# A change to a kernel

A Trainium2 kernel in raw Bass. Each change is traced through the code before it is run; then its result is given, and at the end why.

## The inputs

From the reference program:

~~~python
D_MODEL = 1024
BATCH = 1
SEQ = 1024
DEPTH = 1
GLA_HEADS = 4
GLA_DK = D_MODEL // 16
GLA_DV = D_MODEL // 8
GLA_RANK = 16
GLA_GATE_NORM = 16.0
ML_HEADS = 4
ML_DK = D_MODEL // 16
ML_DV = D_MODEL // 8
ML_CONV = 4
S5_GROUP = 16
S5_WIDTH = D_MODEL // 2
S5_GROUPS = S5_WIDTH // S5_GROUP
S5_STATE = 64
S5_DT_MIN = 0.001
S5_DT_MAX = 0.1
CHUNK = 64
FFN_HIDDEN = ((8 * D_MODEL + 767) // 768) * 256
N_BRANCH = 3
RMS_EPS = 1e-6
IN_SIZES = (
    GLA_HEADS * GLA_DK,
    GLA_HEADS * GLA_DK,
    GLA_HEADS * GLA_DV,
    GLA_RANK,
    GLA_HEADS * GLA_DV,
    ML_HEADS * ML_DK,
    ML_HEADS * ML_DK,
    ML_HEADS * ML_DV,
    ML_HEADS,
    ML_HEADS,
    ML_HEADS * ML_DV,
    S5_WIDTH,
    N_BRANCH * D_MODEL,
)
IN_DIM = sum(IN_SIZES)
DEPTH_2 = 2
MEM_LEN = 256
HEAD_DIM = 64
N_MIX_HEADS = D_MODEL // HEAD_DIM
N_MEM_HEADS = 4
N_TOK_HEADS = N_MIX_HEADS - N_MEM_HEADS
TOK_WIDTH = N_TOK_HEADS * HEAD_DIM
MEM_WIDTH = N_MEM_HEADS * HEAD_DIM
Q_LORA = 384
def setup_inputs(seed=0):
    out = dict(first_inputs(seed))
    for name, value in second_inputs(seed + 1).items():
        if name != "x":
            out[name + "_2"] = value
    return out
def setup_inputs(seed=0):
    import zlib
    import numpy as np
    out = dict(_drawn_inputs(seed))
    spreads = {}
    factors = {'ml_conv_b': 6.677,
     'ml_i_b': 7.322,
     's5_lam_re': 200.0,
     's5_glu_b': 8.0,
     'branch_gate_b': 8.0,
     'mla_q_norm_2': 8.0,
     'mla_kv_norm_2': 8.0,
     'lru_conv_b_2': 20.096,
     'lru_b_rgate_2': 64.0,
     'lru_b_igate_2': 56.961,
     'ln_g_2': 40.268,
     'ln_b_2': 21.52}
    for name, (base, spread) in spreads.items():
        noise = np.random.default_rng([zlib.crc32(name.encode()), seed]).standard_normal(out[name].shape)
        drawn = base * np.exp(spread * noise) if base else spread * noise
        out[name] = jnp.asarray(drawn.astype(out[name].dtype))
    for name, factor in factors.items():
        out[name] = (out[name] * factor).astype(out[name].dtype)
    return out
~~~

## The kernel

This version passes the check below. Parts that the changes do not touch are left out, as marked.

~~~python
import math
from contextlib import ExitStack
import numpy as np
import concourse.bass as bass
from concourse import mybir
F32 = mybir.dt.float32
F32R = mybir.dt.float32r
I32 = mybir.dt.int32
ACT = mybir.ActivationFunctionType
ALU = mybir.AluOpType
AX = mybir.AxisListType
P = 128
D = 1024
T = 1024
DT = D // P
HALF = 512
CH = T // P
RING = 4
# ... lines 19 to 24 left out
HEADS = 4
DK = 64
FFN = 2816
FT = FFN // P
# ... lines 29 to 32 left out
EPS = 1e-6
ALPHA = 4.0 ** 0.25
# ... lines 35 to 39 left out
    at = 0
# ... lines 41 to 52 left out
    at = 0
# ... lines 54 to 60 left out
    def __init__(self, sem, n=0):
        self.sem, self.n = sem, n
    def at(self, k):
        return self.sem, self.n + k
class Link:
    def __init__(self, eng, count):
        self.eng, self.count, self.k, self.i, self.per = eng, count, 0, None, 0
# ... lines 68 to 80 left out
class Part:
    def __init__(self, sp=None, pe=None, act=None, dve=None, pool=None):
        self.sp, self.pe, self.act, self.dve, self.pool = sp, pe, act, dve, pool
        self.left = ()
# ... lines 85 to 90 left out
        at = next(first[2], None)
# ... lines 92 to 100 left out
def build(nc, a):
    ctx = ExitStack()
    with ctx:
        names = {}
        spans = []
        def sb_in(scope, name, shape, dt=F32, high=False):
# ... lines 107 to 126 left out
        def split_in(scope, name, n, cols=T, high=False):
# ... lines 128 to 131 left out
        def sem_again(name):
            return spare.pop(0) if spare else sem(name)
# ... lines 134 to 136 left out
        ps = ctx.enter_context(nc.psum_tensor("ps", [P, 8, HALF], F32))
        pair = [ps[:, 2 * p:2 * p + 2, :].rearrange("p a n -> p (a n)") for p in range(4)]
# ... lines 139 to 152 left out
        ident, ones = C("ident"), C("ones")
# ... lines 154 to 158 left out
        dve_free = sem("dve_free")
# ... lines 160 to 343 left out
        def token_major(chunks, cols, kt, lhs, dest, aside=None, aside_act=None):
# ... lines 345 to 401 left out
            def on_act(act, link):
                for n in slots:
                    yield 0.2
                    round_slot(act, None, n, 0)
            def on_pool(pool, link):
                for n in slots:
                    yield 1.4
                    rest_of_slot(pool, None, n, 0)
# ... lines 410 to 470 left out
        def dense(at, nm, kt, rhs, plan, emit, banks, pace=1.0, store=None, jobs=None, needs=None, due=None,
                  keep=0):
# ... lines 473 to 561 left out
            def on_pool(pool, link):
                for sl in range(slots - keep):
                    yield time_of[slot_at[sl]] + 1.4
                    rest_of_slot(pool, None, s0 + sl + RING, slots)
# ... lines 566 to 581 left out
        def dense_tokens(at, lhs, dest, banks, pace=1.0, store=None):
# ... lines 583 to 630 left out
            def on_pool(pool, link):
                for sl in range(RING):
                    yield slot_time(sl) + 1.4
                    rest_of_slot(pool, None, s0 + sl + RING, RING)
# ... lines 635 to 649 left out
        def statistic(at, total, ready, banks, width, dg, st, root=True):
# ... lines 651 to 672 left out
            def diagonal():
                nc.vector.tensor_tensor(dg, ident.unsqueeze(1).broadcast_to([P, chunks, P]),
                                        st[:, 1].unsqueeze(2).broadcast_to([P, chunks, P]), ALU.mult
                                        ).then_inc(half_diag.sem, 1)
# ... lines 677 to 689 left out
            def on_act(act, link):
                yield at + 1.8
                act.wait_ge(half_stat.sem, ss)
                nc.scalar.activation(st[:, 1], st[:, 0], ACT.Sqrt).then_inc(half_root.sem, 1)
# ... lines 694 to 696 left out
        tokens = lambda h: slice(h * HALF, (h + 1) * HALF)
        LATE_HALVES = [(u, (0, 1)) for u in range(4)] + [(u, (h,)) for h in range(2) for u in range(4, 8)]
        EARLY_HALVES = [(u, (h,)) for h in range(2) for u in range(4)]
        def split_block(n, src, parts, mul=None, func=None):
# ... lines 701 to 796 left out
                def on_act(act, link):
                    yield 0.0
                    act.wait_ge(loaded.sem, 32)
                    nc.scalar.activation(act0[:], V("c", 0, 8), ACT.Silu).then_inc(silu_s.sem, 1)
                    yield S(ADA_SLOTS)
                    act.wait_ge(pe_done.sem, base + ADA_SLOTS)
                    nc.scalar.activation(act0[:, 1:2], act0[:, 1:2], ACT.Copy).then_inc(act_free.sem, 8)
# ... lines 804 to 836 left out
                def on_act(act, link):
                    for n in range(RING):
                        yield at(n) + 8.0
                        round_slot(act, None, n, 0)
                def on_pool(pool, link):
                    for n in range(RING):
                        yield at(n) + 9.5
                        rest_of_slot(pool, None, n, 0)
# ... lines 845 to 891 left out
                def on_act(act, link):
                    for t in range(8):
                        yield A + 1.7 * t + 0.9
                        act.wait_ge(scaled_s.sem, 8 * h + t + 1)
                        nc.scalar.activation(H[0][:, t, cols], x0[:, t, cols], ACT.Identity, bias=mod[:, t:t + 1]
                                             ).then_inc(hi_s.sem, 1)
# ... lines 898 to 998 left out
                def on_pool(pool, link):
                    for n in range(8):
                        yield kv_at + (n + 1) * step + 1.8
                        rest_of_slot(pool, None, n + RING, 0)
# ... lines 1003 to 1064 left out
        def gate_to_memory(at, b, outbox, banks, pace, keep=0):
# ... lines 1066 to 1071 left out
        def merge_part(at, n, b, parts, scope, outbox, banks, pace=1.0, split_to=None, jobs=None, needs=None):
# ... lines 1073 to 1456 left out
                    def diagonal(h):
                        if h >= 2:
                            dve.wait_ge(spread_t.sem, h - 1)
                        nc.vector.tensor_tensor(dg[:, h % 2], ident.unsqueeze(1).broadcast_to([P, CH, P]),
                                                st[:, 1, h * CH:(h + 1) * CH].unsqueeze(2).broadcast_to([P, CH, P]),
                                                ALU.mult).then_inc(diag_s.sem, 1)
# ... lines 1463 to 1504 left out
                def on_act(act, link):
                    for m in range(4):
                        yield gate.end * (m + 1) / 4 + 3.5
                        act.wait_ge(gated_s.sem, m + 1)
                        nc.scalar.activation(YP[0][:, m], Y[:, m], ACT.Copy).then_inc(hi_s.sem, 1)
# ... lines 1510 to 1533 left out
                def on_act(act, link):
                    for m, (out, *_) in enumerate(conv_places):
                        yield times[m] + 8.0
                        act.wait_ge(conv_s.sem, m + 1)
                        nc.scalar.activation(out, out, ACT.Silu).then_inc(silu_s.sem, 1)
# ... lines 1539 to 1598 left out
            c_powers, taps_done, taps_ready = sem("s5_c_powers"), sem("s5_taps_done"), sem("s5_taps_ready")
# ... lines 1600 to 1864 left out
        with ExitStack() as scope:
# ... lines 1866 to 1911 left out
                def on_act(act, link):
                    for t in range(4):
                        yield 0.5 + 3.0 * t
                        nc.scalar.activation(by_block(Y[:, t]), by_step(u_[:, t]), ACT.Gelu_apprx_tanh).then_inc(gelu_s.sem, 1)
                        act.wait_ge(*gelu_s.at(t + 1))
                        nc.scalar.activation(YP[0][:, t], Y[:, t], ACT.Copy).then_inc(hi_s.sem, 1)
# ... lines 1918 to 1920 left out
                def on_dve(dve, link):
                    for t in (0, 2):
                        yield 3.6 + 3.0 * t
                        rest(dve, nc.vector, t, lo_dve)
                def on_pool(pool, link):
                    for t in (1, 3):
                        yield 3.6 + 3.0 * t
                        rest(pool, nc.gpsimd, t, lo_pool)
# ... lines 1929 to 1938 left out
                def on_dve(dve, link):
                    for h in range(2):
                        for u in range(4):
                            yield end(u, h) + 1.2
                            dve.wait_ge(free["act"].sem, glu.freed_half[(u, h)])
                            nc.vector.tensor_tensor(Y[:, u, tokens(h)], Y[:, u, tokens(h)], sig[:, u], ALU.mult
                                                    ).then_inc(gated_s.sem, 1)
                        yield from rest(dve, nc.vector, h, 0, lo2_dve)
                def on_act(act, link):
                    for h in range(2):
                        for u in range(4):
                            yield end(3, h) + 1.0 + 0.7 * u
                            act.wait_ge(*gated_s.at(4 * h + u + 1))
                            nc.scalar.activation(YP[0][:, u, tokens(h)], Y[:, u, tokens(h)], ACT.Copy).then_inc(hi2_s.sem, 1)
# ... lines 1953 to 1958 left out
                def on_pool(pool, link):
                    for h in range(2):
                        yield from rest(pool, nc.gpsimd, h, 1, lo2_pool)
# ... lines 1962 to 1964 left out
            def memory():
# ... lines 1966 to 1982 left out
                def on_pe(pe):
# ... lines 1984 to 2024 left out
                    def inverses(t):
                        for h in heads:
                            yield INV(t) + 7.5 + 2.0 * h
                            bank = 4 if t == 0 else (5, 4, 0, 1)[h]
# ... lines 2029 to 2117 left out
                def on_pool(pool, link):
# ... lines 2119 to 2130 left out
                def on_dve(dve, link):
# ... lines 2132 to 2202 left out
                    def inverse(t):
# ... lines 2204 to 2212 left out
                        for h in heads:
                            yield INV(t) + 8.2 + 2.0 * h
                            bank = 4 if t == 0 else (5, 4, 0, 1)[h]
# ... lines 2216 to 2236 left out
                def on_act(act, link):
                    for t in range(4):
                        yield -8.0 + 1.1 * t
                        nc.scalar.activation(YP[0][:, t], Y[:, t], ACT.Copy).then_inc(hi_s.sem, 1)
# ... lines 2241 to 2259 left out
        with ExitStack() as scope:
            x1, x0 = (sb_in(scope, name, [P, DT, T]) for name in ("mixed", "x0_again"))
            sq = sb_in(scope, "mix_sq", [P, 2, T])
            total = sb_in(scope, "mix_total", [P, T])[:]
            dg = sb_in(scope, "mix_diag", [P, 2, HALF // P, P])
            st = sb_in(scope, "half_stat", [P, 4, 2, HALF // P])
            tmp = sb_in(scope, "half_scaled", [P, 4, HALF])
            x0_s, sq_s, acc_s = sem_again("x0_loaded"), sem_again("mix_squares"), sem_again("mix_sums")
            app_s, res_s, sq2_s, acc2_s = sem_again("mix_scaled"), sem_again("mix_added"), sem_again("mix_squares2"), sem_again("mix_sums2")
            scaled_s, biased_s, hi_s, lo_dve_s, lo_pool_s = (sem_again("ffn_scaled"), sem_again("ffn_biased"), sem_again("ffn_hi"),
                                                             sem_again("ffn_lo_dve"), sem_again("ffn_lo_pool"))
            place = {job: n for n, job in enumerate(LATE_HALVES)}
            def emit(e, link, m, cols, tile, src):
                hs = (0, 1) if m < 4 else (cols.start // HALF,)
# ... lines 2274 to 2279 left out
            def sums(dve, link):
# ... lines 2281 to 2288 left out
            ends = [mixed.job_end[(7, (h,))] for h in range(2)]
            parts = [mixed, Part(dve=sums)]
            H_AT = [ends[0] + 30.5, ends[1] + 33.5]
            def residual(h, ready):
                A = ends[h] + 9.0
# ... lines 2294 to 2321 left out
                def on_pool(pool, link):
                    for t in range(1, 8, 2):
                        yield A + 1.7 * t + 0.8
                        pool.wait_ge(*app_s.at(8 * h + t + 1))
                        pool.wait_ge(*res_s.at(8 * h + t))
                        pool.wait_ge(*x0_s.at(16))
                        nc.gpsimd.tensor_tensor(x1[:, t, cols], x1[:, t, cols], x0[:, t, cols], ALU.add
                                                ).then_inc(res_s.sem, 1)
                def on_act(act, link):
                    for t in range(8):
                        yield A + 1.7 * t + 1.8
                        act.wait_ge(*res_s.at(8 * h + t + 1))
                        if t >= 3:
                            act.wait_ge(*acc2_s.at(7 * h + t - 2))
                        nc.scalar.activation(sq[:, t % 2, cols] if t else total[:, cols], x1[:, t, cols], ACT.Square
                                             ).then_inc(sq2_s.sem, 1)
                return Part(on_sp, None, on_act, on_dve, on_pool)
            def normed(h, ready):
                A = H_AT[h]
# ... lines 2341 to 2374 left out
                def on_pool(pool, link):
                    for t in range(1, 8, 2):
                        yield A + 1.1 * t + 2.0
                        n = 8 * h + t
                        pool.wait_ge(*hi_s.at(n + 1))
                        nc.gpsimd.tensor_tensor(H[1][:, t, cols], tmp[:, n % 4], H[0][:, t, cols].bitcast(F32),
                                                ALU.subtract).then_inc(lo_pool_s.sem, 1)
# ... lines 2382 to 2406 left out
        with ExitStack() as scope:
# ... lines 2408 to 2420 left out
            pre_s, silu_s, up_s, made_s = (sem_again("ffn_gates"), sem_again("ffn_silu"), sem_again("ffn_up"),
# ... lines 2422 to 2454 left out
            def differences():
# ... lines 2456 to 2480 left out
                def on_act(act, link):
                    for t in range(4):
                        yield TA(t) + 5.5
                        act.wait_ge(*diff_s.at(t + 1))
                        for i in (0, 3, 1, 2):
                            nc.scalar.activation(turned[i][0][:, t], quarter[:, SLOT_OF[i]], ACT.Copy).then_inc(t_hi.sem, 1)
                def on_pool(pool, link):
                    for t in range(4):
                        for n, i in ((2, 1), (3, 2)):
                            yield TA(t) + 7.5 + n
                            pool.wait_ge(*t_hi.at(4 * t + n + 1))
                            nc.gpsimd.tensor_tensor(turned[i][1][:, t], quarter[:, SLOT_OF[i]],
                                                    turned[i][0][:, t].bitcast(F32), ALU.subtract
                                                    ).then_inc(t_lo_pool.sem, 1)
                return Part(None, None, on_act, on_dve, on_pool)
            def products():
                into = (0, 1, 3, 0, 3, 0, 2)
                begins = (True, True, True, False, False, False, True)
                MOVING = (("h", 0, 0), ("h", 1, 0), ("t", 0), ("t", 1), ("h", 1, 1), ("t", 2), ("t", 3))
                def moving_of(j, k):
                    what = MOVING[j]
# ... lines 2502 to 2504 left out
                def on_pe(pe):
# ... lines 2506 to 2573 left out
                def on_pool(pool, link):
# ... lines 2575 to 2585 left out
                def on_dve(dve, link):
                    tt = nc.vector.tensor_tensor
                    def sums():
# ... lines 2589 to 2601 left out
                    def results():
                        for g in range(WINO):
                            bank = lambda b: ps[:, 4 * (g % 2) + b]
# ... lines 2605 to 2660 left out
        with ExitStack() as scope:
            X2 = sb_in(scope, "x2", [P, DT, T])
            hs = tuple(sb_in(scope, f"hid_{part}", [P, RING, HALF], F32R) for part in ("hi", "lo"))
            x1r = sb_in(scope, "x1_ring", [P, 4, HALF])
            sq = sb_in(scope, "ffn_sq", [P, 2, HALF])
            total = sb_in(scope, "ffn_total", [P, T])
            dg = sb_in(scope, "ffn_diag", [P, 2, HALF // P, P])
            st = sb_in(scope, "ffn_stat", [P, 2, 2, HALF // P])
            split_s, hid_s, sq_s, acc_s = (sem_again("hid_hi"), sem_again("hid_split"), sem_again("ffn_squares"),
                                           sem_again("ffn_sums"))
            app_s, res_s, hi_s, lo_dve_s, lo_pool_s = (
# ... lines 2672 to 2674 left out
            chunks = [(h, k) for h in range(2) for k in range(0, FT, 2)]
# ... lines 2676 to 2680 left out
            ends = [done_at((2 * h + 2) * FT - 1) for h in range(2)]
# ... lines 2682 to 2687 left out
            def passes():
                def on_pe(pe):
# ... lines 2690 to 2736 left out
                def on_dve(dve, link):
# ... lines 2738 to 2743 left out
                    def sums():
# ... lines 2745 to 2757 left out
                def on_pool(pool, link):
                    for j in range(1, len(steps), 2):
                        yield done_at(j) + 1.5
                        rest_of_slot(pool, None, s0 + j // 2 + RING, 2 * FT)
# ... lines 2762 to 2773 left out
            def residual(h, A, ready, bank):
# ... lines 2775 to 2789 left out
                def on_dve(dve, link):
                    for t in range(10):
# ... lines 2792 to 2805 left out
                        if t >= 2 and t % 2 == 0:
                            dve.wait_ge(*hi_s.at(n - 1))
                            nc.vector.tensor_tensor(H[1][:, t - 2, cols], X2[:, t - 2, cols],
                                                    H[0][:, t - 2, cols].bitcast(F32), ALU.subtract
                                                    ).then_inc(lo_dve_s.sem, 1)
                def on_pool(pool, link):
                    for t in range(1, 10):
                        n = 8 * h + t
                        yield A + 1.7 * t + 0.8
                        if t % 2:
# ... lines 2816 to 2821 left out
                            if t >= 3:
                                pool.wait_ge(*hi_s.at(n - 1))
                                nc.gpsimd.tensor_tensor(H[1][:, t - 2, cols], X2[:, t - 2, cols],
                                                        H[0][:, t - 2, cols].bitcast(F32), ALU.subtract
                                                        ).then_inc(lo_pool_s.sem, 1)
                def on_act(act, link):
                    for t in range(8):
                        yield A + 1.7 * t + 2.2
                        act.wait_ge(*res_s.at(8 * h + t + 1))
                        nc.scalar.activation(H[0][:, t, cols], X2[:, t, cols], ACT.Copy).then_inc(hi_s.sem, 1)
# ... lines 2832 to 2834 left out
            for h in range(2):
                bank = 4 * (1 - h)
                mean = statistic(ends[h] + 6.0, total[:, tokens(h)], [acc_s.at(7 * h + 7)], (bank,), D, dg[:, h], st[:, h])
# ... lines 2838 to 2865 left out
        def attention(iters, U, dq, keys_n, scale, q_of, k_of, v_of, out_of, sfx, rounded, project=None, gating=None):
# ... lines 2867 to 2916 left out
            with ExitStack() as scope:
# ... lines 2918 to 2933 left out
                with nc.Block() as block:
# ... lines 2935 to 2941 left out
                    if causal:
                        @block.sync
                        def _(sp):
# ... lines 2945 to 2948 left out
                            def to_row(u):
                                if u >= 2:
                                    sp.wait_ge(*row_in.at(16 * (u - 1)))
                                sp.wait_ge(dve_free.sem, b_e["dve"] + after["dve"][at[("R", u, 0)]])
# ... lines 2953 to 2977 left out
                    def _(pe):
                        def body(i):
# ... lines 2980 to 3028 left out
                            def to_rows(u):
                                evacuated("dve", ("A", u, CH - 1))
                                nc.tensor.matmul(pair_of(("R", u, 0))[0:CH, 0:P], mx[:, u % 2], ident, start=True,
                                                 stop=True).then_inc(pe_done.sem, 1)
                            for kind, u in seq:
# ... lines 3034 to 3043 left out
                                elif kind == "R":
                                    evacuated("dve", ("A", u, 1))
                                    o = pair_of(("R", u, 0))
                                    for c in range(CH):
                                        mm = nc.tensor.matmul(o[dq:dq + 1, c * P:(c + 1) * P], mx[:, u % 2, c:c + 1],
                                                              ident, start=True, stop=True)
                                    mm.then_inc(pe_done.sem, 1)
                                if kind == "S":
# ... lines 3052 to 3055 left out
                                    mine = [n for n, st in enumerate(steps) if st[0] == u]
                                    for n in mine:
# ... lines 3058 to 3065 left out
                                        if diag:
                                            mm = nc.tensor.matmul(ps[:, 4 + n % 2, 0:P], ident, C("mask_kq"),
# ... lines 3068 to 3081 left out
                    def _(act):
                        def take_part(i, part, u):
                            j = at[(part, u, 0)]
                            act.wait_ge(pe_done.sem, val(i, J, base + j + 1))
                            project.take(part, u, pair[j % 2]).then_inc(act_free.sem, 1)
                        def body(i):
                            for kind, u in seq:
# ... lines 3089 to 3094 left out
                                if kind == "S":
                                    for n, (u2, t, s) in enumerate(steps):
                                        if u2 != u:
                                            continue
# ... lines 3099 to 3113 left out
                    def _(dve):
                        link = Link(dve, dve_own)
                        def take_maxima(i, u, b):
                            j = at[("A", u, b)]
                            dve.wait_ge(pe_done.sem, val(i, J, base + j + 1))
                            if causal:
                                ins = nc.vector.tensor_reduce(mx[:, u % 2, b:b + 1], pair[j % 2][:, 0:(b + 1) * P],
                                                              AX.X, ALU.max)
                            else:
                                ins = nc.vector.tensor_reduce(mx[:, u % 2, 4 * b:4 * b + 4],
                                                              pair[j % 2].rearrange("p (j k) -> p j k", k=MEM),
                                                              AX.X, ALU.max)
                            ins.then_inc(dve_free.sem, 1)
                        def normalise(i, u, t):
                            mine = slice(64 * (u % 2), 64 * (u % 2) + 64)
                            other = slice(64 - 64 * (u % 2), 128 - 64 * (u % 2))
                            dve.wait_ge(pe_o.sem, val(i, len(steps), b_o + step_at[(u, t, last(t))] + 1))
                            link(nc.vector.reciprocal(rec[mine], ps[other, 6 + t]))
# ... lines 3132 to 3134 left out
                        def body(i):
# ... lines 3136 to 3138 left out
                            for kind, u in seq:
                                if kind == "P":
# ... lines 3141 to 3143 left out
                                    nc.vector.tensor_tensor(q_, pair[j % 2][64:96], rot[64:96], ALU.mult)
                                    link(nc.vector.tensor_tensor(t_b[64:96], pair[j % 2][96:128], rot[96:128], ALU.mult))
                                    link(nc.vector.tensor_tensor(q_, q_, t_b[64:96], ALU.add))
                                    nc.vector.tensor_copy(rounded(u)[0][64:96], q_).then_inc(dve_free.sem, 1)
                                    dve.wait_ge(dve_free.sem, val(i, after["dve"][-1], b_e["dve"] + after["dve"][j]))
# ... lines 3149 to 3151 left out
                                if kind == "R":
                                    j = at[("R", u, 0)]
                                    dve.wait_ge(pe_done.sem, val(i, J, base + j + 1))
                                    if causal:
                                        if u >= 2:
                                            dve.wait_ge(*row_s.at(16 * (u - 1)))
                                        nc.vector.tensor_scalar(neg[:, u % 2], pair[j % 2][0:CH, 0:P], -1.0, None, ALU.mult
                                                                ).then_inc(dve_free.sem, 1)
                                    else:
                                        nc.vector.tensor_scalar(q_of(u)[dq:dq + 1], pair[j % 2][dq:dq + 1], -1.0, None,
                                                                ALU.mult).then_inc(dve_free.sem, 1)
# ... lines 3163 to 3180 left out
            dve_free.n += after["dve"][-1] * iters
# ... lines 3182 to 3217 left out
                            if pairs:
                                nc.vector.tensor_copy(qm[0:64, u], pairs[64:128, u // 2])
                over([(k_in, 16), (v_in, 16)])
                if pairs:
                    pairs_scope.close()
                attention(1, MEM_HEADS, 64, MEM, 0.125, lambda u: qm[:, u], lambda u: km[:, u],
                          lambda u, s: vm[:, s, u],
                          lambda i, u: Z[64 * (u % 2):64 * (u % 2) + 64, 6 + u // 2], f"_m{layer}",
                          lambda u: (qr[:, u], kr[:, u]))
# ... lines 3227 to 3283 stand in the diff
                    for t in range(8):
                        yield A + 1.3 * t + 3.0
                        sp.wait_ge(*biased_s.at(8 * h + t + 1))
                        sp.dma_start(kept[:, t, cols], x[:, t, cols]).then_inc(stored.sem, 16)
                def on_dve(dve, link):
                    for t in range(10):
                        yield A + 1.3 * t
                        n = 8 * h + t
# ... lines 3292 to 3297 stand in the diff
                                    dve.wait_ge(*hi_s.at(n - 3))
                            nc.vector.scalar_tensor_tensor(tmp[:, n % 4], x[:, t, cols], V("ln_g", 8 * layer + t),
                                                           ps[:, bank], ALU.mult, ALU.mult).then_inc(scaled_s.sem, 1)
                        if split and t >= 2 and t % 2 == 0:
                            dve.wait_ge(*hi_s.at(n - 1))
                            nc.vector.tensor_tensor(split[1][:, t - 2, cols], x[:, t - 2, cols],
                                                    split[0][:, t - 2, cols].bitcast(F32), ALU.subtract
                                                    ).then_inc(lo_dve_s.sem, 1)
                def on_act(act, link):
                    for t in range(8):
                        yield A + 1.3 * t + 0.9
                        n = 8 * h + t
                        act.wait_ge(*scaled_s.at(n + 1))
                        nc.scalar.activation(x[:, t, cols], tmp[:, n % 4], ACT.Identity, bias=V("ln_b", 8 * layer + t)
                                             ).then_inc(biased_s.sem, 1)
                        if split:
                            act.wait_ge(*biased_s.at(n + 1))
                            nc.scalar.activation(split[0][:, t, cols], x[:, t, cols], ACT.Copy).then_inc(hi_s.sem, 1)
                def on_pool(pool, link):
                    for t in range(1, 8, 2):
                        yield A + 1.3 * t + 2.4
                        pool.wait_ge(*hi_s.at(8 * h + t + 1))
# ... lines 3320 to 3338 stand in the diff
            def on_dve(dve, link):
                for n, m in enumerate(tiles):
                    yield -4.0 + 2.0 * n
                    nc.vector.tensor_tensor(z[:, m], z[:, m], g(m), ALU.mult).then_inc(gated_s.sem, 1)
                for n, m in enumerate(tiles):
                    yield -1.0 + 1.0 * n
                    dve.wait_ge(*hi_s.at(first + n + 1))
                    nc.vector.tensor_tensor(lo[:, m], z[:, m], hi[:, m].bitcast(F32), ALU.subtract).then_inc(lo_s.sem, 1)
            def on_act(act, link):
                for n, m in enumerate(tiles):
                    yield -2.5 + 2.0 * n
                    act.wait_ge(*gated_s.at(first + n + 1))
                    nc.scalar.activation(hi[:, m], z[:, m], ACT.Copy).then_inc(hi_s.sem, 1)
            return Part(None, None, on_act, on_dve)
        up = slice(64, 128)
# ... lines 3354 to 3363 left out
        with ExitStack() as scope:
# ... lines 3365 to 3397 left out
            with ExitStack() as s2:
# ... lines 3399 to 3402 left out
                sq = sb_in(s3, "latent_sq", [P, T])
                sq_at = spans[-1][0]
                total = sb_in(s3, "latent_total", [P, T])
                total_at = spans[-1][0]
                dg = sb_in(s3, "latent_diag", [P, CH, P])
                dg_at = spans[-1][0]
                st = sb_in(s3, "latent_stat", [P, 2, CH])
# ... lines 3410 to 3412 left out
                sq_s, acc_s, app_s, hi_s, lo_s, roped = (sem_again("latent_squares"), sem_again("latent_sums"),
# ... lines 3414 to 3430 left out
                closing = dense(first.end, 8, 8, from_h, ["act"] * 8, emit, (6, 7), 1.33,
                                (outbox, lambda m: closing_out[:, m]))
                def latent_norm(at, tiles, weight, banks, spread):
                    n = len(tiles)
                    def on_act(act, link):
                        for t in tiles:
# ... lines 3437 to 3439 left out
                            if t > tiles[0] + 1:
                                act.wait_ge(*acc_s.at(1))
                            nc.scalar.activation(sq[:] if t > tiles[0] else total[:], c[:, t], ACT.Square
                                                 ).then_inc(sq_s.sem, 1)
# ... lines 3444 to 3447 left out
                    def on_dve(dve, link):
                        for t in tiles[1:]:
                            yield at + 1.6 * (t - tiles[0]) + 1.3
                            dve.wait_ge(*sq_s.at(t + 1))
                            if t == 2:
                                dve.wait_ge(*acc_s.at(1))
                            nc.vector.tensor_tensor(total[:], total[:], sq[:], ALU.add).then_inc(acc_s.sem, 1)
                        for t in tiles:
# ... lines 3456 to 3460 left out
                            nc.vector.scalar_tensor_tensor(tmp[t % 2][:], c[:, t], V(weight, t - tiles[0]),
                                                           pair[banks[0] // 2], ALU.mult, ALU.mult).then_inc(app_s.sem, 1)
                    def on_pool(pool, link):
                        for t in tiles:
                            yield at + 18.5 + 3.0 * (t - tiles[0])
                            pool.wait_ge(*hi_s.at(t + 1))
                            nc.gpsimd.tensor_tensor(c_lo[:, t], tmp[t % 2][:], c_hi[:, t].bitcast(F32), ALU.subtract
                                                    ).then_inc(lo_s.sem, 1)
                    return Part(None, None, on_act, on_dve, on_pool)
                parts = []
                for at, tiles, weight, width, banks, sums in ((6.0, (0, 1, 2), "q_norm", 384, (0, 1), 2),
                                                              (36.0, (3, 4), "kv_norm", 256, (2, 3), 3)):
                    mean = statistic(at + 7.0, total[:], [acc_s.at(sums)], banks, width, dg[:], st[:])
                    parts += [mean, latent_norm(at, tiles, weight, banks, mean.done)]
# ... lines 3475 to 3486 left out
                score_s, exp_s, sum_s, made_s = (sem_again("mem_scores"), sem_again("mem_weights"), sem_again("mem_sums"),
                                                 sem_again("mem_heads_made"))
                steps = [(u, t, c) for u in range(MEM_HEADS) for t in range(2) for c in range(2)]
                def memory_heads(A, S, pace, ready):
                    X = lambda n: S + pace * n
                    def on_sp(sp):
                        yield A - 3.0
                        for wait in ready:
# ... lines 3495 to 3509 left out
                    def on_act(act, link):
                        for u in range(MEM_HEADS):
                            yield A + 3.2 * u
                            if u == 0:
                                for wait in ready:
# ... lines 3515 to 3520 left out
                        for n in range(len(steps)):
                            yield X(n) + 1.0
                            act.wait_ge(*score_s.at(n + 1))
                            if n >= 4:
                                act.wait_ge(*sum_s.at(n - 3))
                            nc.scalar.activation(weight_of(n), ps[:, n % 4], ACT.Exp, scale=0.125).then_inc(exp_s.sem, 1)
                    def on_pe(pe):
                        for u in range(MEM_HEADS):
                            yield A + 3.2 * u + 1.5
                            pe.wait_ge(*qk_s.at(u + 1))
                            for b in range(2):
                                if u:
                                    pe.wait_ge(*taken_s.at(2 * u + b - 1))
                                for j in range(4):
                                    mm = nc.tensor.matmul(pair[b][:, j * MEM:(j + 1) * MEM],
# ... lines 3536 to 3540 left out
                        nc.tensor.matmul(ps[0:MEM_HEADS * CH, 4, 0:P], mx[:].rearrange("p u c -> p (u c)"), ident, start=True,
                                         stop=True).then_inc(max_s.sem, 1)
                        def weigh(n):
# ... lines 3544 to 3547 left out
                            nc.tensor.matmul(ps[:, 4 + t], vm[:, c, u], weight_of(n), start=(c == 0), stop=(c == 1)
                                             ).then_inc(sum_s.sem, 1)
# ... lines 3550 to 3564 left out
                    def on_dve(dve, link):
                        for u in range(MEM_HEADS):
                            for b in range(2):
                                yield A + 3.2 * u + 2.5 + 1.2 * b
                                dve.wait_ge(*max_s.at(2 * u + b + 1))
                                nc.vector.tensor_reduce(mx[:, u, 4 * b:4 * b + 4], pair[b].rearrange("p (j k) -> p j k", k=MEM),
# ... lines 3571 to 3575 left out
                        for u in range(MEM_HEADS):
                            mine = slice(64 * (u % 2), 64 * (u % 2) + 64)
                            other = slice(64 - 64 * (u % 2), 128 - 64 * (u % 2))
                            for t in range(2):
                                yield X(4 * u + 2 * t + 3) + 1.0
                                dve.wait_ge(*sum_s.at(4 * u + 2 * t + 2))
# ... lines 3582 to 3586 left out
                free_now = [lo_s.at(5), app_s.at(5), mean.done, (act_free.sem, first.freed[3]), (dve_free.sem, first.freed[1])]
# ... lines 3588 to 3677 left out
        with ExitStack() as scope:
# ... lines 3679 to 3681 left out
            parts, ready_at, there, used = closing_norm(
# ... lines 3683 to 3696 left out
        with ExitStack() as scope:
# ... lines 3698 to 3730 left out
            def recurrence():
# ... lines 3732 to 3737 left out
                def on_pe(pe):
# ... lines 3739 to 3772 left out
                def on_pool(pool, link):
                    for t in range(6):
                        yield G[t] + 6.0
                        pool.wait_ge(*i_s.at(t + 1))
                        nc.gpsimd.tensor_tensor(ig[:, t % 2], ig[:, t % 2], xc[:, t % 2], ALU.mult).then_inc(in_s.sem, 1)
# ... lines 3778 to 3894 left out
    at, parts = 0, []
# ... lines 3896 to 3943 left out
        at, n = VEC[name]
# ... lines 3945 to 3965 left out
        at, n = CONST[name]
# ... lines 3967 to 4019 left out
~~~

## The check

Each version is built for the chip and then run in the instruction-level simulator with its race detector on. The run must end, and the outputs must be finite and agree with the reference within bounds. A version can fail by a data race, a semaphore race, a deadlock, NaN or inf, wrong values, a read of memory that it has not written, or a refusal by the build. The simulator fills memory that was never written with NaN and refuses most reads of bytes that still belong to an earlier tile.

## Change 1, to the kernel above

~~~diff
--- before.py
+++ after.py
@@ -3227,57 +3227,146 @@
         def closing_norm(layer, z_parts, x, x_loaded, needs, kept, split, scope):
             sq = sb_in(scope, "ln_sq", [P, 2, HALF])
             total = sb_in(scope, "ln_total", [P, T])
-            dg = sb_in(scope, "ln_diag", [P, 2, HALF // P, P])
-            st = sb_in(scope, "ln_stat", [P, 4, 2, HALF // P])
+            sq_total = sb_in(scope, "ln_square_total", [P, T])
+            dg = sb_in(scope, "ln_diag", [P, 2, 2, HALF // P, P])
+            st = sb_in(scope, "ln_stat", [P, 2, 4, HALF // P])
+            rest_mean = sb_in(scope, "ln_rest_mean", [P, 2, HALF])
             tmp = sb_in(scope, "ln_scaled", [P, 4, HALF])
-            acc_s, cen_s, sq_s, acc2_s, scaled_s, biased_s, hi_s, lo_dve_s, lo_pool_s = (
-                sem_again("ln_sums"), sem_again("ln_centered"), sem_again("ln_squares"), sem_again("ln_square_sums"),
-                sem_again("ln_scaled"), sem_again("ln_biased"), sem_again("ln_hi"), sem_again("ln_lo_dve"),
-                sem_again("ln_lo_pool"))
+            acc_s, shift_s, pre_s, sq_s, acc2_s, sum_s, scaled_s, biased_s, hi_s, lo_dve_s, lo_pool_s = (
+                sem_again("ln_sums"), sem_again("ln_shift"), sem_again("ln_shifted"), sem_again("ln_squares"),
+                sem_again("ln_square_sums"), sem_again("ln_shifted_sums"), sem_again("ln_scaled"), sem_again("ln_biased"),
+                sem_again("ln_hi"), sem_again("ln_lo_dve"), sem_again("ln_lo_pool"))
+            narrow_s, moment_s, mdiag_s, var_s, root_s, rdiag_s, mean_s, inverse_s, copied_s, cen_dve_s, cen_pool_s = (
+                sem_again("ln_narrow"), sem_again("ln_moments"), sem_again("ln_mean_diagonal"), sem_again("ln_variance"),
+                sem_again("ln_root"), sem_again("ln_inverse_diagonal"), sem_again("ln_mean_spread"),
+                sem_again("ln_inverse_spread"), sem_again("ln_mean_copied"), sem_again("ln_centered_dve"),
+                sem_again("ln_centered_pool"))
             def emit(e, link, m, cols, tile, src):
                 if m == 0:
                     link.eng.wait_ge(*x_loaded)
+                if m >= 4:
+                    link.eng.wait_ge(*pre_s.at(m - 3))
                 return nc.vector.scalar_tensor_tensor(x[:, m, cols], x[:, m, cols], ALPHA, src, ALU.mult, ALU.add)
             out = dense(0.0, 8, 8, moving(z_parts), ["dve"] * 8, emit, PAIRS, jobs=LATE_HALVES, needs=needs)
             ends = [out.job_end[(7, (h,))] for h in range(2)]
-            def sums(dve, link):
-                for n, (m, hs) in enumerate(LATE_HALVES[1:], 1):
-                    yield out.job_end[(m, hs)] + 1.0
-                    cols = slice(hs[0] * HALF, (hs[-1] + 1) * HALF)
-                    dve.wait_ge(dve_free.sem, out.freed_half[(m, hs[0])])
-                    if n > 1:
-                        dve.wait_ge(*acc_s.at(n - 1))
-                    nc.vector.tensor_tensor(total[:, cols], total[:, cols] if n > 1 else x[:, 0, cols], x[:, m, cols], ALU.add
-                                            ).then_inc(acc_s.sem, 1)
-            parts = [out, Part(dve=sums)]
-            def center(h, A, ready, bank):
+            E3 = out.job_end[(3, (0, 1))]
+            def shift():
+                def on_dve(dve, link):
+                    for m in range(1, 4):
+                        yield out.job_end[(m, (0, 1))] + 1.0
+                        dve.wait_ge(dve_free.sem, out.freed_half[(m, 0)])
+                        if m > 1:
+                            dve.wait_ge(*acc_s.at(m - 1))
+                        nc.vector.tensor_tensor(total[:], total[:] if m > 1 else x[:, 0], x[:, m], ALU.add
+                                                ).then_inc(acc_s.sem, 1)
+                    for n, m in enumerate((4, 5, 6, 7, 0, 1, 2, 3)):
+                        yield E3 + 5.0 + 1.3 * n
+                        if n == 0:
+                            dve.wait_ge(*shift_s.at(1))
+                        nc.vector.scalar_tensor_tensor(x[:, m], pair[0], -1.0 / (4 * P * (ALPHA if m >= 4 else 1.0)), x[:, m],
+                                                       ALU.mult, ALU.add).then_inc(pre_s.sem, 1)
+                def on_pe(pe):
+                    yield E3 + 4.0
+                    pe.wait_ge(*acc_s.at(3))
+                    for h in range(2):
+                        mm = nc.tensor.matmul(ps[:, h], ones, total[:, tokens(h)], start=True, stop=True)
+                    mm.then_inc(shift_s.sem, 1)
+                return Part(None, on_pe, None, on_dve)
+            items = [(t, h) for t in range(4) for h in range(2)] + [(t, h) for h in range(2) for t in range(4, 8)]
+            def squared_at(t, h):
+                if t < 4:
+                    return E3 + 11.2 + 1.3 * t + 0.7 * h
+                return max(out.job_end[(t, (h,))] + 1.1, E3 + 17.2 + t - 4)
+            def squares():
+                def on_act(act, link):
+                    for i, (t, h) in enumerate(items):
+                        yield squared_at(t, h)
+                        if t < 4:
+                            act.wait_ge(*pre_s.at(5 + t))
+                        else:
+                            act.wait_ge(dve_free.sem, out.freed_half[(t, h)])
+                        if i >= 4:
+                            act.wait_ge(*acc2_s.at(i - 3))
+                        nc.scalar.activation(sq[:, i % 2] if t else sq_total[:, tokens(h)], x[:, t, tokens(h)], ACT.Square
+                                             ).then_inc(sq_s.sem, 1)
+                def on_dve(dve, link):
+                    for i, (t, h) in enumerate(items):
+                        if t == 0:
+                            continue
+                        if t > 4:
+                            yield squared_at(t, h)
+                            n = 3 * h + t - 5
+                            dve.wait_ge(dve_free.sem, out.freed_half[(t, h)])
+                            if t > 5:
+                                dve.wait_ge(*sum_s.at(n))
+                            nc.vector.tensor_tensor(total[:, tokens(h)], total[:, tokens(h)] if t > 5 else x[:, 4, tokens(h)],
+                                                    x[:, t, tokens(h)], ALU.add).then_inc(sum_s.sem, 1)
+                        yield squared_at(t, h) + 0.9
+                        dve.wait_ge(*sq_s.at(i + 1))
+                        if i > 2:
+                            dve.wait_ge(*acc2_s.at(i - 2))
+                        nc.vector.tensor_tensor(sq_total[:, tokens(h)], sq_total[:, tokens(h)], sq[:, i % 2], ALU.add
+                                                ).then_inc(acc2_s.sem, 1)
+                return Part(None, None, on_act, on_dve)
+            parts = [out, shift(), squares()]
+            def moments(h, A):
                 cols = tokens(h)
+                chunks = HALF // P
+                def on_pe(pe):
+                    yield A
+                    pe.wait_ge(*sum_s.at(3 * h + 3))
+                    pe.wait_ge(*acc2_s.at(10 + 4 * h))
+                    for n, what in enumerate((total, sq_total)):
+                        for c in range(chunks):
+                            mm = nc.tensor.matmul(ps[:, 2 + h, chunks * n + c:chunks * n + c + 1],
+                                                  what[:, h * HALF + c * P:h * HALF + (c + 1) * P], ones[:, 0:1], start=True,
+                                                  stop=True)
+                    mm.then_inc(narrow_s.sem, 1)
+                    yield A + 2.9
+                    pe.wait_ge(*mdiag_s.at(h + 1))
+                    nc.tensor.matmul(ps[:, h], ones, dg[:, h, 0].rearrange("p c j -> p (c j)"), start=True, stop=True
+                                     ).then_inc(mean_s.sem, 1)
+                    yield A + 5.6
+                    pe.wait_ge(*rdiag_s.at(h + 1))
+                    nc.tensor.matmul(ps[:, 2 + h], ones, dg[:, h, 1].rearrange("p c j -> p (c j)"), start=True, stop=True
+                                     ).then_inc(inverse_s.sem, 1)
+                def diagonal(n, of):
+                    return nc.vector.tensor_tensor(dg[:, h, n], ident.unsqueeze(1).broadcast_to([P, chunks, P]),
+                                                   of.unsqueeze(2).broadcast_to([P, chunks, P]), ALU.mult)
                 def on_dve(dve, link):
-                    for t in range(10):
-                        yield A + 1.7 * t
-                        if t < 8:
-                            if t == 0:
-                                dve.wait_ge(*ready)
-                            nc.vector.tensor_tensor(x[:, t, cols], x[:, t, cols], ps[:, bank], ALU.subtract
-                                                    ).then_inc(cen_s.sem, 1)
-                        if t >= 3:
-                            dve.wait_ge(*sq_s.at(8 * h + t - 1))
-                            if t > 3:
-                                dve.wait_ge(*acc2_s.at(7 * h + t - 3))
-                            nc.vector.tensor_tensor(total[:, cols], total[:, cols], sq[:, t % 2], ALU.add
-                                                    ).then_inc(acc2_s.sem, 1)
+                    yield A + 1.3
+                    dve.wait_ge(*narrow_s.at(h + 1))
+                    nc.vector.tensor_scalar(st[:, h, 0:2].rearrange("p n c -> p (n c)"), ps[:, 2 + h, 0:2 * chunks], 1.0 / D,
+                                            None, ALU.mult).then_inc(moment_s.sem, 1)
+                    dve.wait_ge(*moment_s.at(h + 1))
+                    diagonal(0, st[:, h, 0]).then_inc(mdiag_s.sem, 1)
+                    link(nc.vector.tensor_tensor(st[:, h, 2], st[:, h, 0], st[:, h, 0], ALU.mult))
+                    nc.vector.scalar_tensor_tensor(st[:, h, 2], st[:, h, 1], EPS, st[:, h, 2], ALU.add, ALU.subtract
+                                                   ).then_inc(var_s.sem, 1)
+                    yield A + 4.0
+                    dve.wait_ge(*root_s.at(h + 1))
+                    link(nc.vector.reciprocal(st[:, h, 3], st[:, h, 3]))
+                    diagonal(1, st[:, h, 3]).then_inc(rdiag_s.sem, 1)
+                    for t in range(4):
+                        yield A + 4.9 + 0.7 * t
+                        if t == 0:
+                            dve.wait_ge(*mean_s.at(h + 1))
+                        nc.vector.tensor_tensor(x[:, t, cols], x[:, t, cols], ps[:, h], ALU.subtract).then_inc(cen_dve_s.sem, 1)
                 def on_act(act, link):
-                    for t in range(8):
-                        yield A + 1.7 * t + 1.0
-                        n = 8 * h + t
-                        act.wait_ge(*cen_s.at(n + 1))
-                        if t >= 3:
-                            act.wait_ge(*acc2_s.at(7 * h + t - 2))
-                        elif h and t:
-                            act.wait_ge(*acc2_s.at(7))
-                        nc.scalar.activation(sq[:, t % 2] if t else total[:, cols], x[:, t, cols], ACT.Square
-                                             ).then_inc(sq_s.sem, 1)
-                return Part(None, None, on_act, on_dve)
+                    yield A + 3.0
+                    act.wait_ge(*var_s.at(h + 1))
+                    nc.scalar.activation(st[:, h, 3], st[:, h, 2], ACT.Sqrt).then_inc(root_s.sem, 1)
+                    yield A + 4.3
+                    act.wait_ge(*mean_s.at(h + 1))
+                    nc.scalar.activation(rest_mean[:, h], ps[:, h], ACT.Copy).then_inc(copied_s.sem, 1)
+                def on_pool(pool, link):
+                    for t in range(4, 8):
+                        yield A + 5.2 + 1.3 * (t - 4)
+                        if t == 4:
+                            pool.wait_ge(*copied_s.at(h + 1))
+                        nc.gpsimd.tensor_tensor(x[:, t, cols], x[:, t, cols], rest_mean[:, h], ALU.subtract
+                                                ).then_inc(cen_pool_s.sem, 1)
+                return Part(None, on_pe, on_act, on_dve, on_pool)
             def normed(h, A, ready, bank):
                 cols = tokens(h)
                 def on_sp(sp):
@@ -3292,6 +3381,7 @@
                         if t < 8:
                             if t == 0:
                                 dve.wait_ge(*ready)
+                            dve.wait_ge(*(cen_dve_s.at(4 * h + t + 1) if t < 4 else cen_pool_s.at(4 * h + t - 3)))
                             if n >= 4:
                                 dve.wait_ge(*biased_s.at(n - 3))
                                 if split:
@@ -3320,19 +3410,14 @@
                         nc.gpsimd.tensor_tensor(split[1][:, t, cols], x[:, t, cols], split[0][:, t, cols].bitcast(F32),
                                                 ALU.subtract).then_inc(lo_pool_s.sem, 1)
                 return Part(on_sp, None, on_act, on_dve, on_pool if split else None)
-            made = []
+            ready_at = [end + 3.2 + 8.0 for end in ends]
             for h in range(2):
-                A = ends[h] + (2.0 if h == 0 else 9.0)
-                mean = statistic(A, total[:, tokens(h)], [acc_s.at(7 + 4 * h)], (2 * h,), D, dg[:, h], st[:, 2 * h], False)
-                parts += [mean, center(h, A + 5.0, mean.done, 2 * h)]
-                made.append(A + 20.0)
-                var = statistic(made[h], total[:, tokens(h)], [acc2_s.at(7 * h + 7)], (2 * h + 1,), D, dg[:, h],
-                                st[:, 2 * h + 1])
-                parts += [var, normed(h, made[h] + 7.0, var.done, 2 * h + 1)]
-            ready_at = [at + 7.0 for at in made]
+                parts += [moments(h, ends[h] + 3.2), normed(h, ready_at[h], inverse_s.at(h + 1), 2 + h)]
             there = lambda k, h: [(lo_pool_s if k % 2 else lo_dve_s).at((8 * h + k) // 2 + 1)]
             stored.n += 16 * 16
-            used = [(acc_s, 11), (cen_s, 16), (sq_s, 16), (acc2_s, 14), (scaled_s, 16), (biased_s, 16)]
+            used = [(acc_s, 3), (shift_s, 1), (pre_s, 8), (sq_s, 16), (acc2_s, 14), (sum_s, 6), (scaled_s, 16), (biased_s, 16),
+                    (narrow_s, 2), (moment_s, 2), (mdiag_s, 2), (var_s, 2), (root_s, 2), (rdiag_s, 2), (mean_s, 2),
+                    (inverse_s, 2), (copied_s, 2), (cen_dve_s, 8), (cen_pool_s, 8)]
             return parts, ready_at, there, used + ([(hi_s, 16), (lo_dve_s, 8), (lo_pool_s, 8)] if split else
                                                    [(hi_s, 0), (lo_dve_s, 0), (lo_pool_s, 0)])
         def last_products(tiles, z, g, hi, lo, gated_s, hi_s, lo_s, first):
~~~

### Trace

1. Hunks, in order.
- Allocations: adds `sq_total` [P,T] and `rest_mean` [P,2,HALF], doubles `dg` to [P,2,2,4,P], reshapes `st` to [P,2,4,4]. Semaphores go from 9 to 22.
- `emit`: tiles m>=4 wait on `pre_s`.
- `shift()`: sums tiles 0-3 into `total`, PE writes banks 0 and 1, DVE rewrites all of `x`.
- `squares()`: ACT squares and DVE sums replace `sums` and `center`.
- `moments(h, A)`: PE banks 2+h and h, DVE statistics, ACT root and copy, centering on DVE (t 0-3) and Pool (t 4-7).
- `normed`: one added wait; its bank becomes 2+h.
- Tail: new `ready_at`, new `used` counts.

2. Space. `sq_total` adds 4096 bytes per partition, `dg` 4096, `rest_mean` 4096; `st` stays at 128. Growth is 12 KiB. The callers' scopes are left out, so no total can be formed. This stays an open but unshown risk.

3. Algebra. `total` after three adds is x0+x1+x2+x3. `ones` times it gives the sum over 4*128 = 512 entries, and `-1.0 / (4 * P * ...)` makes minus their mean. For m<4 that is added directly. For m>=4 it is added divided by ALPHA before `emit` multiplies by ALPHA, so the result is ALPHA*x + src - shift. Is the later `total` too small, since it holds only tiles 4-7? The shifted tiles 0-3 sum to zero over their 512 entries per token, so tiles 4-7 alone give the sum of all 1024. `sq_total` holds all eight squares. Variance is (E+EPS) - mean*mean with `ALU.add, ALU.subtract`. The shift cannot change a layer norm. Values are right, with only fp32 rounding.

4. `pre_s`. Order is 4,5,6,7,0,1,2,3. `emit` for m=4 waits value 1, m=7 waits 4; both halves use the same values. ACT for t waits `pre_s.at(5 + t)`: t=0 needs 5, t=3 needs 8. All match. Could `emit` (4,0) sit on the DVE queue before the first pre operation and hang? That operation is at E3+5.0. A half tile with three split products over 8 k tiles is 24 matmuls of about 0.213 us, about 5.1, so its evacuation falls after E3+5.1. For m=5 the margin is 6.3 against about 10.2. The scheduling lines are left out; the order by these numbers holds, narrowly for m=4.

5. PE at E3+4.0 waits `acc_s.at(3)`. DVE issues that add at E3+1.0, after waiting `freed_half` of (3,0). The tile-3 evacuation depends on PE job 3, which is already issued. PE then increments `shift_s`, DVE pre proceeds, `emit` (4,0) proceeds. No cycle is seen. The shift matmuls may fall inside job 4's accumulation, which is harmless in another bank, because `start` clears bits only in its own bank per the Trainium skill's PSUM page. What banks `PAIRS` names is left out; the removed norm already used bank 0 while second-half jobs ran, though its first use was later than E3+4.

6. `squares` by hand. Items 0,1 are (0,0),(0,1), written to `sq_total`. Item 2 is (1,0) in slot 0, item 3 is (1,1) in slot 1. DVE item i leaves `acc2_s` at i-1. ACT item 4 reuses slot 0, waits `acc2_s.at(1)`, which is item 2's read. Item 15 waits 12, item 13's read. DVE item 3 waits 1, item 15 waits 13. Item 11 (7,0) leaves 10 and item 15 leaves 14, matching `at(10 + 4 * h)`. Item 2 reads `sq_total` half 0 behind `sq_s.at(3)`, which covers item 0.

7. `sum_s`. h=0: t=5 n=0, t=6 waits 1, t=7 waits 2, final 3. h=1: t=5 n=3, t=6 waits 4, final 6. `at(3 * h + 3)` matches. `total` is overwritten at t=5; its old reader is the shift matmul, and DVE waited `shift_s` before every pre operation. Reading x4 at t=5 is covered by the wait for tile 5's evacuation on the same increasing `dve_free`.

8. `moments` first part. Lhs is a [128,128] slice, rhs `ones[:, 0:1]`, eight single columns 0-7 of bank 2+h. Each is one matmul with `start=True`, so cleared bits do no harm. DVE waits `narrow_s`, scales 8 columns into `st[:, h, 0:2]`, which is contiguous, then waits its own `moment_s` before reading. The square goes through `link` before the variance. Root waits `var_s`; reciprocal is linked before the diagonal. Every same-engine read after write has a wait.

9. Bank reuse. PE overwrites bank h behind `mdiag_s`. The previous readers, the pre operations, ended before `pre_s` 8, hence before the squares of tile 3 and the `acc2_s` value on which PE waited. PE overwrites bank 2+h behind `rdiag_s`, after DVE's read behind `narrow_s`. Both are closed.

10. Bank h after `mean_s`. ACT runs `nc.scalar.activation(rest_mean[:, h], ps[:, h], ACT.Copy)` and DVE runs `x - ps[:, h]`, both released by `mean_s.at(h + 1)`. Does anything order them? DVE does not wait `copied_s`; only the estimates A+4.3 and A+4.9 separate them. The Trainium skill's PSUM page says ScalarE-read with VectorE-read on one bank and quadrant collides on the chip. Both accesses are reads, so no bytes change and an ordinary race between a write and another access does not arise. Whether the simulator's detector counts two reads of a bank is not shown. This is the weakest place.

11. Centering. DVE and Pool write disjoint tiles. Earlier readers of x, the ACT squares and DVE sums, are covered by PE's waits and then `narrow_s`, or by `mean_s` and `copied_s`. Pool reads SBUF only, since `rest_mean` replaces PSUM, so the operand is legal. `cen_dve_s.at(4 * h + t + 1)` gives 1-4 and 5-8; `cen_pool_s.at(4 * h + t - 3)` gives the same for t=4-7. `normed` waits each before scaling.

12. Order of waits in `moments`: DVE A+1.3, PE A+2.9, ACT root A+3.0, DVE A+4.0, ACT copy A+4.3, center A+4.9, Pool A+5.2, PE A+5.6, `normed` A+8. Each wait is on something issued earlier, so no cycle appears.

13. `used`: acc 3, shift 1, pre 8, sq 16, acc2 14, sum 6, nine small ones at 2, centered 8 and 8, scaled and biased 16. All 22 names appear with the counts found above. Each semaphore has one incrementing engine. The total number of semaphores in the kernel is left out.

14. Weighing. No fault is certain. The riskiest new access is the unordered ACT and DVE read of bank h; two reads conflict only if the detector enforces bank exclusivity. Next are the 12 KiB of growth and the unseen `PAIRS`. Write ordering, counts and values close, with `mean_s`, `copied_s` and the `cen` waits guarding the main new paths. The forecast is a pass, with a bank conflict the likeliest failure.

Verdict before the run: it passes the check (chance of passing: 66 in 100).

### Result

The version failed with a data race.

~~~text
PsumBankConflict: PSUM bank conflict (core 0): DVE READ(ps) and the earlier Activation READ(ps) both use PSUM bank 0, partitions 0-31, and nothing orders them: the earlier instruction is Activation instruction #1188 and engine DVE is only synchronized with Activation instructions through #1187.
Prior Instruction I-20548 : ACT Activation wait:S[s5_b_turned]>=17 out=[dt.float32@ln_rest_mean_sb1_19772_set:[[1024, 128], [1, 512]]] in=[dt.float32@ps_set:[[4096, 128], [1, 512]], 0, 1, 0] func=ActivationFunctionType.Copy  update:S[s5_c_powers]++1
Current Instruction I-20758 : DVE TensorTensor wait:S[s5_b_turned]>=17 out=[dt.float32@x3_sb1_19750_set:[[8192, 128], [1, 512]]] in=[dt.float32@x3_sb1_19750_set:[[8192, 128], [1, 512]], dt.float32@ps_set:[[4096, 128], [1, 512]]] op=AluOpType.subtract  update:S[s5_taps_done]++1
~~~

## Trying a fix

Step 10 found it: `mean_s` releases Activation #1188, the `rest_mean` copy, and DVE I-20758, the centering subtract, onto bank 0. Both wait for 17 on one semaphore; neither orders the other. `copied_s` before DVE's loop supplies that for both halves.

~~~diff
--- before.py
+++ after.py
@@ -3352,4 +3352,5 @@
                         if t == 0:
                             dve.wait_ge(*mean_s.at(h + 1))
+                            dve.wait_ge(*copied_s.at(h + 1))
                         nc.vector.tensor_tensor(x[:, t, cols], x[:, t, cols], ps[:, h], ALU.subtract).then_inc(cen_dve_s.sem, 1)
                 def on_act(act, link):
~~~

The copy is ACT's only read of bank h here, and its increment now precedes all four DVE subtracts of that half. ACT's root and copy depend on DVE work placed before A+4.9, so the wait likely closes no cycle. No space, count or increment changes. The remaining risk is a later conflict with left-out users of banks 0 to 3, or wrong values that this conflict hid. Chance of passing: 85 in 100.

The patched version passed the check.

The pass confirms that ordering ACT's copy before DVE's subtracts removes the conflict in both halves, with no second fault in the simulator; the patched version was not run on a chip. It cures the fault. It gives up any overlap of the copy with that half's DVE subtracts. The kept wait on `mean_s` is redundant, since ACT passes that wait before it increments `copied_s`. No other printed place needs the same mend.

## Why change 1 failed

Two reads of one PSUM bank and quadrant by different engines must be ordered: the Trainium skill's PSUM page counts "reads against reads included". On a chip, overlapping reads raise `PSUM_COLLISION`, status 1004, mostly with wrong data; whether these would overlap was not run. Before the change, `center` read the mean's bank on DVE alone, and ACT squared `x` from SBUF behind `cen_s`.

The trace in hindsight. Step 10 found the exact pair and both waits, then left the rule open. It wrote "Both accesses are reads, so no bytes change" and "Whether the simulator's detector counts two reads of a bank is not shown". The PSUM page it cited counts reads against reads as a collision, with wrong data returned. The printed waits, with no DVE wait on `copied_s`, were therefore enough to call the unordered pair a hazard on the chip and to rate failure above a pass. Step 14 instead called no fault certain and forecast a pass.

Step 6 covers item 2 with `sq_s.at(3)`; that holds, since ACT issues items 0 and 1 first. Step 13 holds in its nine semaphores used twice and its total of 22. The 12 KiB of growth and the banks of `PAIRS`, held as risks, are unchanged in the patched version, which passed.

To carry over. When a change lets two of TensorE, ScalarE and VectorE access the same 32-partition quadrant of one PSUM bank, check that waits, direct or through other engines, order the two accesses. A shared wait on a producer does not order its two readers, and two reads conflict as well.
